# A change to a kernel

A Trainium2 kernel in raw Bass. Each change is traced through the code before it is run; then its result is given, and at the end why.

## The inputs

From the reference program:

~~~python
D_MODEL = 1024
BATCH = 1
SEQ = 256
DEPTH = 2
HEAD_DIM = 64
BLOCK = 128
ROPE_THETA = 10000.0
EPS = 1e-6
A_HEADS = 8
IDX_HEADS = 4
IDX_DIM = 64
TOPK_MAX = 256
B_Q_HEADS = 8
B_KV_HEADS = 2
WINDOW = 128
C_HEADS = 8
A_WIDTH = A_HEADS * HEAD_DIM
B_WIDTH = B_Q_HEADS * HEAD_DIM
B_KV_WIDTH = B_KV_HEADS * HEAD_DIM
C_WIDTH = C_HEADS * HEAD_DIM
SPLIT_SIZES = (
    A_WIDTH, A_WIDTH, A_WIDTH, A_WIDTH,
    IDX_HEADS * IDX_DIM, IDX_DIM, IDX_HEADS,
    B_WIDTH, B_KV_WIDTH, B_KV_WIDTH, B_WIDTH,
    C_WIDTH, C_WIDTH, C_WIDTH, C_WIDTH,
    D_MODEL, D_MODEL, D_MODEL,
)
D_IN = int(sum(SPLIT_SIZES))
SPLIT_OFFSETS = [int(o) for o in np.cumsum(SPLIT_SIZES)[:-1]]
CTX_LEN = 256
GRID_W = 64
N_MIXERS = 4
GROUP_W = D_MODEL // N_MIXERS
D_MIX = GROUP_W * N_MIXERS
HG_DK = 64
HG_DV = 64
HG_HEADS = GROUP_W // HG_DV
HG_CHUNK = 64
GA_HEADS = GROUP_W // HEAD_DIM
GA_KV = GA_HEADS // 2
DF_V = 64
DF_QK = DF_V // 2
DF_HEADS = GROUP_W // DF_V
WN_KV = WN_HEADS // 2
def setup_inputs(seed=0):
    out = dict(first_inputs(seed))
    for name, value in second_inputs(seed + 1).items():
        if name != "x":
            out[name + "_2"] = value
    return out
def setup_inputs(seed=0):
    import zlib
    import numpy as np
    out = dict(_drawn_inputs(seed))
    spreads = {}
    factors = {'norm_g': 8.0,
     'b_ada': 7.13,
     'sinks': 8.0,
     'w_br_a': 3.265,
     'w_br_b': 3.764,
     'final_g': 2.832,
     'ctx_2': 4.631,
     'b_ada_2': 8.0,
     'hg_lb_logits_2': 8.0,
     'hg_norm_g_2': 45.002,
     'ga_q_norm_g_2': 8.0,
     'ga_k_norm_g_2': 22.012,
     'df_lambda_2': 8.0,
     'df_subln_g_2': 64.0,
     'wn_sink_2': 64.0}
    for name, (base, spread) in spreads.items():
        noise = np.random.default_rng([zlib.crc32(name.encode()), seed]).standard_normal(out[name].shape)
        drawn = base * np.exp(spread * noise) if base else spread * noise
        out[name] = __import__('jax').numpy.asarray(drawn.astype(out[name].dtype))
    for name, factor in factors.items():
        out[name] = (out[name] * factor).astype(out[name].dtype)
    return out
~~~

## The kernel

This version passes the check below. Parts that the changes do not touch are left out, as marked.

~~~python
from contextlib import ExitStack
import numpy as np
import concourse.bass as bass
from concourse import mybir
F32 = mybir.dt.float32
U32 = mybir.dt.uint32
ALU = mybir.AluOpType
ACT = mybir.ActivationFunctionType
AX = mybir.AxisListType
P = 128
D = 1024
T = 256
KB = D // P
HD = 64
DEPTH = 2
TOPK = T // 4
RING = 5
BANKS = 3
CONDS = 2
STRIPS = 4
OPS = 3
CREDIT = 2
NEG = -1e30
TAKEN = -3e38
W_SCALE = 4 ** -0.5 * 64 ** -0.5
ALPHA = (2.0 * DEPTH) ** 0.25
LAM_INIT = [0.8 - 0.6 * float(np.exp(-0.3 * l)) for l in range(DEPTH)]
LEVELS = [0, 1, 2, 4, 8, 16, 32, 64, 128]
A_Q, A_K, A_V, A_G, I_Q, I_K, I_W = 0, 512, 1024, 1536, 2048, 2304, 2368
B_Q, B_K, B_V, B_G, C_Q, C_K, C_V, C_G, M_A = 2372, 2884, 3012, 3140, 3652, 4164, 4676, 5188, 5700
H_Q, H_I, H_F, H_B, G_Q, G_K, G_V = 0, 256, 512, 768, 1024, 1280, 1408
F_Q, F_K, F_V, N_Q, N_K, N_V, G_L = 1536, 1792, 2048, 2304, 2560, 2688, 2816
def span(a, n):
    return np.arange(a, a + n)
def pair_heads(n):
    return np.concatenate([span(h * HD, HD) for b in range(n // 2) for h in (b, n // 2 + b)])
class Job:
    def __init__(self, kind, qt, maps, keys, seq=0, layer=0):
        self.kind, self.qt, self.maps, self.keys, self.seq, self.layer = kind, qt, maps, keys, seq, layer
EIGHT = [(b, s) for s in (0, 1) for b in range(4)]
HALVES = [[(b, s) for s in (0, 1) for b in (2 * h, 2 * h + 1)] for h in (0, 1)]
JOBS_ONE = [Job("B", 0, EIGHT, P)] + [Job("B", 1, m, T) for m in HALVES]
JOBS_ONE += [Job("C", b % 2, [(b, 0), (b, 1)], T) for b in range(4)]
JOBS_ONE += [Job("A", 0, EIGHT, P)] + [Job("A", 1, m, T) for m in HALVES]
def jobs_ctx():
    out = [Job(kind, qt, HALVES[0], T, 1) for kind in ("G", "N") for qt in (0, 1)]
    return out + [Job("F", qt, [(b, r) for r in range(4)], T, 1) for qt in (0, 1) for b in (0, 1)]
def jobs_latent(layer):
    out = [Job(kind, qt, [(b, 0), (b, 1)], 2 * T, 0, layer) for kind in ("G", "N") for qt in (0, 1) for b in (0, 1)]
    return out + [Job("F", qt, [(h // 2, 2 * (h % 2)), (h // 2, 2 * (h % 2) + 1)], 2 * T, 0, layer)
                  for qt in (0, 1) for h in range(4)]
def softmaxes(jobs, n):
    return sum(j.kind != "C" for j in jobs[:n])
LEAD = [("iq", 0), ("ik", 0), ("bq", 0), ("bq", 1)]
UNIT_KINDS = ("mva", "mvd", "lead", "proj", "merge", "out", "outa", "outb")
EARLY, LATE = (0, 1, 2, 3, 6, 7), (4, 5)
ONE_PROJ = ("iq", "ik", "bv", "bq", "cq", "ck", "cv", "aq", "ak", "av", "gate", "m")
CARRIED = ("kk", "vv", "ff", "fb", "hi", "fk", "fv")
def has_unit(item):
    return item[0] in UNIT_KINDS
def of_one(sec, item):
    if item[0] == "proj":
        return item[1] in ONE_PROJ
    return item[0] in ("merge", "out") and sec.block == 1 and item[-1] != (1,)
def layer_of(sec, q):
    return q if sec.name == "two0" else sec.layer
def proj_layer(sec, name, q):
    return layer_of(sec, q) if name in CARRIED else 0 if q else sec.layer
def weave(jobs, fill):
    s = []
    def more():
        if fill:
            s.extend(fill.pop(0))
    for n in range(jobs + 2):
        if n < jobs:
            s.append(("logits", n))
            more()
            s.append(("soft", n))
        if n >= 2:
            s.append(("mix", n - 2))
        if 1 <= n <= jobs:
            s.append(("turn", n - 1))
            more()
    return s
def group(tag, g):
    return [("mva", 2 * g, tag), ("mva", 2 * g + 1, tag)]
def modulate(s, at, lag, groups):
    out = []
    for n, item in enumerate(s):
        out.append(item)
        for (tag, g), a in zip(groups, at):
            if a == n:
                out += group(tag, g)
            if a + lag == n:
                out.append(("ada", g, tag))
    return out
def modulate_on_vector(s, at, lags, groups):
    out = []
    for n, item in enumerate(s):
        out.append(item)
        for (tag, g), a in zip(groups, at):
            if n == a[lags[2]]:
                out.append(("col", g, tag))
        for (tag, g), a in zip(groups, at):
            for h in range(2):
                if n == a[lags[h]]:
                    out.append(("mvd", 2 * g + h, tag))
    return out
def proj(name, q=0, i=0):
    return ("proj", name, i, (q,))
def one_start(led):
    s = [("take", 0), ("rot", "iq", 0), ("take", 1), ("rot", "ik", 0), proj("bv"), ("rest", 2), ("take", 2), ("rot", "bq", 0),
         ("dots", 0), ("rest", 3), ("take", 3), ("rot", "bq", 1), ("dots", 1), proj("cq"), proj("cq", 0, 1), proj("ck")]
    s = s if led else [("start",), proj("iq"), proj("ik"), ("rot", "iq", 0), proj("bv"), ("rot", "ik", 0), proj("bq"),
          ("dots", 0), proj("bq", 0, 1), ("rot", "bq", 0), ("dots", 1), proj("cq"), ("rot", "bq", 1),
          proj("cq", 0, 1), proj("ck")]
    fill = [[proj("ck", 0, 1)], [proj("cv")], [proj("cv", 0, 1)],
            [proj("aq")], [proj("aq", 0, 1), ("rot", "aq", 0)], [proj("ak"), ("rot", "aq", 1)],
            [proj("ak", 0, 1), ("rot", "ak", 0)], [proj("av"), ("rot", "ak", 1)], [proj("av", 0, 1)]]
    return s, fill
def heavy(s):
    return [n for n, i in enumerate(s) if i[0] in ("proj", "merge", "out")]
def script_one0():
    s, fill = one_start(True)
    fill += [[proj("gate", 0, i)] for i in range(6)] + [[proj("m", 0, i)] for i in range(4)]
    s += weave(len(JOBS_ONE), fill) + [i for f in fill for i in f]
    s += [("gates",), ("sig", 0)]
    s += [proj("m", 0, i) for i in range(4, 8)] + [("sig", 1), ("merge", 0, 0), ("merge", 0, 1)]
    s += [proj("m", 0, i) for i in range(8, 12)] + [("sig", 2), ("merge", 1, 0), ("merge", 1, 1)]
    s += [("merge", 2, 0), ("merge", 2, 1)] + [("out", i, (0,)) for i in range(4)]
    groups = [("w0", 4), ("w0", 5)] + [("w1", g) for g in range(5)]
    at = heavy(s)
    s = modulate_on_vector(s, [at[7 + 9 * n // 2:] for n in range(len(groups))], (0, 2, 4), groups)
    return s + [("stats",)]
def ctx_scan():
    out = [([("level", 1, LEVELS[i - 2])] if i > 1 else []) + [("prep", 1, m)] for i, m in enumerate(LEVELS)]
    out += [[("level", 1, LEVELS[-2]), ("prep", 1, "khat")], [("level", 1, LEVELS[-1])], [("hout", 1)], [("sq", "h1")]]
    return out + [[("khatT", 1), ("norm", "h1")], [("state", 1)]]
def latent_scan():
    out = [[("prep", 0, 0)]]
    out += [([("level", 0, LEVELS[i - 1])] if i else []) + [("prep", 0, m)] for i, m in enumerate(LEVELS[1:])]
    return out + [[("level", 0, LEVELS[-2]), ("prep", 0, "qc")], [("level", 0, LEVELS[-1])], [], [("hout", 0)], [("sq", "h0")],
                  [("norm", "h0")]]
def script_one1():
    s, fill = one_start(False)
    fill[8].append(("small",))
    fill += [[proj("kk", 1)], [proj("vv", 1)], [proj("gq", 1), ("sq", "gk1")], [proj("gate", 0, 0), ("norm", "gk1")],
             [proj("gate", 0, 1), ("sq", "gq1")], [proj("gate", 0, 2), ("norm", "gq1")], [proj("gate", 0, 3)],
             [proj("gate", 0, 4)], [proj("gate", 0, 5)], [proj("hq", 1)], [proj("ff", 1)], [proj("fb", 1)],
             [proj("hi", 1), proj("nq", 1)], [("gates",), proj("m", 0, 0), ("gap", 1), ("decay", 1), proj("m", 0, 1)]]
    tail = [[proj("m", 0, 2)], [proj("m", 0, 3), ("sig", 0)], [proj("fk", 1)], [proj("fq", 1)], [("merge", 0, 0)], [("merge", 0, 1)],
            [proj("fv", 1)]]
    tail += [[proj("m", 0, i)] for i in range(4, 8)] + [[("sig", 1), ("merge", 1, 0)], [("merge", 1, 1)]]
    tail += [[proj("m", 0, i)] for i in range(8, 12)] + [[("sig", 2), ("merge", 2, 0)], [("merge", 2, 1)]]
    tail += [[("out", i, (0,))] for i in range(4)]
    jobs = JOBS_ONE + jobs_ctx()
    at = len(fill)
    slots = 2 * len(jobs) - at
    fill += [[] for _ in range(slots)]
    for n, items in enumerate(tail):
        fill[at + n * slots // len(tail)] += items
    for h, items in enumerate(ctx_scan()):
        fill[min(at + h, len(fill) - 1)] += items
    s += weave(len(jobs), fill) + [i for f in fill for i in f]
    s = modulate(s, heavy(s)[2::4][:6], 2, [("v0", g) for g in range(6)])
    n = s.index(("ada", 3, "v0")) + 1
    s[n:n] = [("mod", "v0"), ("feed", 1, "v0")]
    s[1:1] = group("w1", 5)
    s.insert(s.index(proj("iq")) + 1, ("ada", 5, "w1"))
    s.insert(s.index(("rot", "iq", 0)) + 1, ("cond",))
    s += [proj("g", 1, 0), ("stats",), proj("g", 1, 1), ("feed", 0, "v0"), ("sq", "f1"), proj("g", 1, 2),
          ("norm", "f1"), proj("g", 1, 3), ("final",)]
    return s
def latent_start(between):
    more = lambda: [between.pop(0)] if between else []
    s = [proj("kk"), proj("vv"), ("rot", "nk", 0), ("sq", "gk0"), proj("gq")] + more()
    s += [("norm", "gk0"), proj("ff"), ("sq", "gq0"), ("rot", "gk", 0)] + more()
    return s + [("norm", "gq0"), proj("fb"), ("rot", "gq", 0), ("decay", 0)] + more()
def lay(fill, start, stop, items):
    pieces = []
    for item in items:
        if isinstance(item, list):
            pieces[-1] += item
        elif has_unit(item):
            pieces += [[("half", item)], [item]]
        else:
            pieces[-1].append(item)
    for n, piece in enumerate(pieces):
        slot = fill[start + n * (stop - start) // len(pieces)]
        if piece[0][0] == "half" or ("half", piece[0]) in slot:
            slot += piece
        else:
            slot[0:0] = piece
def lay_scan(fill, start, step, steps):
    for n, items in enumerate(steps):
        fill[start + int(n * step)] += items
def script_two0():
    out = lambda i: ("out", i, (1,))
    s = [proj("kk"), proj("vv"), ("silu", 1), ("gate", 1, 0), ("gate", 1, 1), ("rot", "nk", 0), ("sq", "gk0"), proj("gq"), ("norm", "gk0"),
         ("sq", "gq0"), proj("ff"), proj("fb"), ("rot", "gk", 0), ("gap", 0), ("norm", "gq0"), ("half", out(0)), ("rot", "gq", 0),
         ("decay", 0), out(0)]
    jobs = jobs_latent(0)
    fill = [[] for _ in range(2 * len(jobs))]
    fill[0] += [proj("hq")]
    lay_scan(fill, 3, 1.4, latent_scan())
    fill[24] += [("silu", 0), ("gate", 0, 0)]
    for h, items in ((22, [("gap", 1)]), (23, [("decay", 1)]), (25, [("prep", 1, "khat")]), (27, [("khatT", 1)]), (29, [("state", 1)])):
        fill[h] += items
    groups = list(enumerate((1, 3, 5, 7)))
    for g, h in groups:
        fill[h] += group("v1", g)
    lay(fill, 1, 24, [proj("nq"), out(1), ("rot", "nq", 0), out(2), out(3), ("mean", 1), proj("fk"), ("var", 1),
                      proj("fq"), ("rot", "fk", 0), ("mod", "v1"), proj("fv"), ("rot", "fq", 0), proj("hi"), ("feed", 1, "v1"), proj("ff", 1),
                      proj("fb", 1), proj("g"), proj("g", 0, 1), proj("g", 0, 2), proj("g", 0, 3)])
    lay(fill, 25, 32, [proj("hi", 1)] + [("outa", i, (0,)) for i in range(3)])
    for g, h in groups:
        fill[h + 1].append(("ada", g, "v1"))
    s += weave(len(jobs), fill)
    s += [("sq", "f0"), ("half", ("outa", 3, (0,))), ("norm", "f0"), ("outa", 3, (0,)), ("gate", 0, 1), proj("vv", 1), ("outb", (0,))]
    return s + [("mean", 0), ("half", proj("kk", 1)), ("var", 0), ("feed", 0, "v1"), proj("kk", 1)]
def script_two1():
    s = [proj("kk"), ("sq", "gk1"), proj("vv"), ("norm", "gk1"), ("rot", "nk", 0), ("sq", "gk0"), proj("gq"), ("norm", "gk0"),
         ("sq", "gq0"), proj("ff"), ("affine", 0, 0), proj("fb"), ("rot", "gk", 0), ("gap", 0), ("norm", "gq0"), ("half", proj("hq")), ("rot", "gq", 0),
         ("decay", 0), proj("hq")]
    jobs = jobs_latent(1)
    fill = [[] for _ in range(2 * len(jobs))]
    lay_scan(fill, 1, 1.34, latent_scan())
    fill[15] += [("silu", 0)]
    fill[20] += [("gate", 0, 0)]
    lay(fill, 0, 20, [proj("nq"), proj("g"), ("rot", "nq", 0), proj("g", 0, 1), proj("fk", 1), proj("fk"), proj("g", 0, 2), ("rot", "fk", 0),
                      proj("fq"), proj("g", 0, 3), ("rot", "fq", 0), proj("hi"), proj("fv"), proj("fv", 1)])
    for g, h in ((4, 19), (5, 21)):
        fill[h] += group("v1", g)
        fill[h + 1].append(("row", g))
    for i in range(4):
        fill[22 + i].append(("flip", i))
    lay(fill, 24, 32, [("outa", i, (0,)) for i in range(3)])
    n = next(h for h, items in enumerate(fill) if ("norm", "h0") in items)
    fill[n].remove(("norm", "h0"))
    fill[n].insert(0, ("norm", "h0"))
    s += weave(len(jobs), fill) + [("sq", "f0"), ("half", ("outa", 3, (0,))), ("norm", "f0"), ("gate", 0, 1), ("outa", 3, (0,))]
    return s + [("outb", (0,)), ("settle", 0), ("settle", 1)]
def last_differential(jobs, seq):
    return max(n for n, j in enumerate(jobs) if j.kind == "F" and j.seq == seq)
def quick(g):
    return [("mve", 2 * g), ("mve", 2 * g + 1)]
PROLOGUE = [("stats",)] + quick(0) + [("ada", 0, "w0")] + quick(2) + [("ada", 2, "w0"), ("lift", 0), ("lead", 0), ("lead", 1)]
PROLOGUE += quick(1) + [("lead", 2), ("ada", 1, "w0")] + quick(3) + [("lead", 3), ("ada", 3, "w0"), ("lift", 1), ("more", 3)]
PROLOGUE += [("rest", 0), ("rest", 1)]
class Section:
    def __init__(self, name, script, block, layer=0, jobs=(), before=None):
        self.name, self.script, self.block, self.layer, self.jobs = name, script, block, layer, jobs
        kinds = [i[0] for i in script]
        n = {}
        self.total = sum(self.events(i) for i in script)
        self.phase = (before.phase + before.total) % BANKS if before else 0
        for b in range(BANKS):
# ... lines 258 to 260 left out
        n["maxed"] = softmaxes(jobs, len(jobs))
        n["rope_done"] = n["shuffled"] = n["sine_done"] = kinds.count("rot")
        n["soft_ready"] = n["sticks_done"] = n["clamped"] = sum(j.kind == "C" for j in jobs)
        n["cond_ready"] = kinds.count("cond") + (name == "prologue")
        n["worked"] = kinds.count("mvd")
        n["rs_ready"] = kinds.count("stats")
        n["u_scaled"] = n["u_ready"] = KB * kinds.count("start") + KB // 2 * kinds.count("lift")
        n["fed"] = KB * kinds.count("feed")
        n["finished"] = kinds.count("final")
        n["dots_ready"] = n["relu_done"] = n["picked"] = kinds.count("dots")
        n["gates_done"] = n["merged_ready"] = kinds.count("gates")
        n["branch_ready"] = 3 * kinds.count("gates")
        n["y_ready"] = kinds.count("gate")
        n["silu_done"] = kinds.count("silu")
        n["sig_done"] = kinds.count("sig")
        n["squares_ready"] = 4 * kinds.count("stats")
        n["centred"] = n["vsquares"] = 4 * kinds.count("mean")
        n["vrs_ready"] = kinds.count("var")
        n["x_scaled"] = n["x_normed"] = KB * kinds.count("affine")
        n["u_part"] = KB * sum(i[0] == "feed" and i[1:] != (1, "v0") for i in script)
        n["sq_done"] = n["nrs_ready"] = n["normed"] = kinds.count("sq")
        n["decay_f"] = n["decay_log"] = n["cums_ready"] = kinds.count("decay")
        n["ops_ready"] = kinds.count("prep")
        n["gaps_ready"] = n["decays_ready"] = sum(i[0] == "prep" and i[2] != 0 for i in script)
        self.per = n
    def events(self, item):
        kind = item[0]
        if kind in ("mva", "mve"):
            return item[1] % 2
        return {"proj": 1, "out": 1, "ada": 1, "stats": 1, "outa": 1, "outb": 4, "col": 1, "row": 1, "flip": 1, "merge": 2, "norm": 1, "level": 2, "khatT": 2, "state": 1,
                "hout": 1, "mean": 1, "var": 1}.get(kind, 0)
    def units(self):
        out = []
        for item in self.script:
            item = item[1] if item[0] == "half" else item
            if has_unit(item) and item not in out:
                out.append(item)
        return out
    def event(self, item):
        e, seen = self.phase, []
        for i in self.script:
            i = i[1] if i[0] == "half" else i
            if i == item:
                return e
            if i not in seen:
                e += self.events(i)
                seen.append(i)
    def readers(self, s, m):
        if m == "khat":
            e = self.event(("khatT", s))
            return [e, e + 1]
        if m == "qc":
            return [self.event(("hout", s))]
        e = self.event(("level", s, m))
        return [e, e + 1]
    def index(self, item):
        return [i for i in self.script if i[0] == item[0]].index(item)
SECTIONS = []
for _args in (("prologue", PROLOGUE, 1), ("one0", script_one0(), 1, 0, JOBS_ONE),
              ("one1", script_one1(), 1, 0, JOBS_ONE + jobs_ctx()),
              ("two0", script_two0(), 2, 0, jobs_latent(0)), ("two1", script_two1(), 2, 1, jobs_latent(1))):
    SECTIONS.append(Section(*_args, before=SECTIONS[-1] if SECTIONS else None))
STARTS = {"rope_done": CREDIT, "normed": 1, "x_normed": 1, "ops_ready": 1}
for _q in ("logits_ready", "exps_done", "probs_ready", "turned", "turns_copied", "mixed", "y_copied"):
    STARTS[_q] = CREDIT
class Walk:
    def __init__(self, eng):
        self.eng = eng
        self.base = dict(STARTS)
        self.links = 0
    def at(self, name, k):
        count = self.base.get(name, 0) + k
        assert count > 0, (name, k)
        return count
    def fills(self, e):
        return self.at(f"full{e % BANKS}", e // BANKS + 1 - (e % BANKS < self.sec.phase))
    def linked(self):
        self.links += 1
        return self.links
    def items(self):
        e, u = self.sec.phase, 0
        self.first, self.begun = {}, {}
        for item in self.sec.script:
            if item in self.begun:
                at = self.begun[item]
                assert e <= at[0] + BANKS, item
                yield item, *at
                continue
            whole = item[1] if item[0] == "half" else item
            assert whole not in self.first, whole
            self.first[whole] = e
            yield item, e, u
            if whole is not item:
                self.begun[whole] = (e, u)
            e += self.sec.events(whole)
            u += has_unit(whole)
    def run(self, body):
        for self.sec in SECTIONS:
            body(self, self.sec)
            for q, c in self.sec.per.items():
                self.base[q] = self.base.get(q, 0) + c
SQUARES = ["ident", "ones", "halves", "nones", "ntri", "firsts"]
SWAPPED = np.concatenate([np.r_[16 * j:16 * j + 16, 32 + 16 * j:48 + 16 * j] for j in range(2)])
def swap_heads(cols):
    return cols.reshape(-1, HD)[:, SWAPPED].reshape(-1)
def signed_sine(angles, near):
    lower = np.arange(P) % (2 * near) < near
    return np.where(lower[:, None], -np.sin(angles), np.sin(angles))
def rope_angles(width, axial):
    tok = np.arange(T, dtype=np.float32)
    if axial:
        inv = (np.float32(10000.0) ** (-np.arange(0, width // 2, 2, dtype=np.float32) / np.float32(width // 2)))
        row, col = np.repeat(np.arange(T // 64, dtype=np.float32), 64), tok % 64
        r, c = row[:, None] * inv, col[:, None] * inv
        ang = np.concatenate([r, r, c, c], axis=1)
    else:
        inv = np.float32(1.0) / (np.float32(10000.0) ** (np.arange(0, width, 2, dtype=np.float32) / np.float32(width)))
        r = tok[:, None] * inv[None, :]
        ang = np.concatenate([r, r], axis=1)
    return np.tile(ang.astype(np.float32).T, (P // width, 1))
def constants():
# ... lines 382 to 397 left out
    late = [np.concatenate([np.zeros((P, T)), f], axis=1) for f in far]
    for m in LEVELS[1:-1]:
        two.append(((i // (2 * m) == j // (2 * m)) & (i // m != j // m)).astype(np.uint32).view(np.float32))
    return [np.ascontiguousarray(np.concatenate([np.asarray(a, np.float32) for a in g], axis=1)) for g in (common, one, two, late)]
ONE_B, ONE_G, ONE_SINK, ONE_COND, ONE_W = 0, 24, 32, 40, 40 + KB * CONDS
TWO_B, TWO_G, TWO_BETA, TWO_LB, TWO_HN, TWO_QN, TWO_KN, TWO_SUB, TWO_SINK, TWO_LAM, TWO_W = (
    0, 24, 32, 40, 44, 45, 46, 47, 48, 52, 180)
def place(layer, q):
    return q if layer == 0 else 1 - q
class Memory:
    def __init__(self, sb, psum):
# ... lines 409 to 417 left out
        self.mean = sb("mean", [P, T])
        self.mods = {tag: sb("mod_" + tag, [P, 24, CONDS]) for tag in ("w0", "w1", "v0", "v1")}
        self.fold = self.mods["w0"][:, 0:2 * KB, :].rearrange("p (i k) c -> p i k c", i=2)
        self.beta = self.mods["w0"][:, 2 * KB:2 * KB + KB // 2, :].rearrange("p a c -> p (a c)")
# ... lines 422 to 435 left out
        REGION = 25984
# ... lines 437 to 440 left out
        def cut(sizes):
            at, out = 0, {}
            for q, n in sizes:
                out[q] = region[:, at:at + n]
                at += n
            assert at <= REGION, at
            return out
# ... lines 448 to 452 left out
        self.one = {q: blocks(a) if q in ("aq", "ak", "iq", "ik", "bq", "cq", "ck", "gate", "m", "y", "product") else a
                    for q, a in r.items()}
        self.one["top"] = self.small[:, 4:12]
        self.one["av"] = r["av"].rearrange("p (t n) -> p t n", t=2)
# ... lines 457 to 468 left out
        latent = {"y": halves(0, 2048), "FG": fg(5120), "ff": halves(11776, 512), "fb": halves(12288, 512), "hq": halves(12800, 512),
                  "hi": tiles(13312), "gq": halves(13824, 512), "nq": halves(14336, 512), "fq": halves(14848, 512),
                  "g": halves(15360, 2048)}
        ctx0 = {"ff": halves(2048, 512), "fb": halves(2560, 512), "hq": halves(3072, 512), "hi": tiles(3584), "g": halves(2048, 2048),
                "gq": halves(4096, 512), "fq": halves(4096, 512), "nq": halves(4608, 512), "FG": fg(5120), "y": halves(23936, 2048)}
        ctx1 = {"ff": halves(23936, 512), "fb": halves(24448, 512), "hi": tiles(24960), "FG": fg(2048)}
        self.of = {(0, 0): latent, (0, 1): latent, (1, 0): ctx0, (1, 1): ctx1}
# ... lines 476 to 480 left out
        self.pair = [region[:, 19840:23936].rearrange("p (s n) -> p s n", s=2), region[:, 17792:21888].rearrange("p (s n) -> p s n", s=2)]
        for (q, l), b in list(self.of.items()):
            b = self.of[q, l] = dict(b)
            n = place(l, q)
            b["gk"], b["nk"] = self.pair[l][:, n, 0:256], self.pair[l][:, n, 256:512]
            b["fk"] = self.pair[l][:, n, 512:1024].rearrange("p (b t) -> p b t", t=T)
            b["gv"] = self.pair[l][:, n, 1024:1280].rearrange("p (k n) -> p k n", n=P)
            b["nv"] = self.pair[l][:, n, 1280:1536].rearrange("p (k n) -> p k n", n=P)
# ... lines 489 to 496 left out
        self.t2 = {"cos64": t[:, 0:256], "sin64": t[:, 256:512],
                   "cos32": t[:, 512:768], "sin32": t[:, 768:1024], "window": [t[:, 1024:1536], t[:, 1536:2048]]}
        self.levels = {m: t[:, 2048 + i * P:2048 + (i + 1) * P].bitcast(U32) for i, m in enumerate(LEVELS[1:-1])}
        self.bank = [psum(f"event{b}", [P, 512]) for b in range(BANKS)]
        self.LG = psum("logits", [P, 1024])
# ... lines 502 to 504 left out
def arrival(w, name, i, q):
    return w.first[("proj", name, i, (q,))]
def wide(ap, n):
    return ap.unsqueeze(1).broadcast_to([P, n, ap.shape[-1]])
def rope_of(sec):
    return [i[1:] for i in sec.script if i[0] == "rot"]
def value_of(mem, job, m, kt):
    b, part = job.maps[m]
# ... lines 513 to 524 left out
def key_of(mem, job, rows, b):
    if job.kind == "B":
        return mem.one["ik"][rows, 1, 0:job.keys]
    if job.kind == "A":
        return mem.one["ak"][rows, b, 0:job.keys]
    at = {"G": 0, "N": 256, "F": 512 + 256 * b}[job.kind]
    pair = mem.pair[job.layer][rows]
    return pair[:, place(job.layer, 1), at:at + 256] if job.seq else pair[:, :, at:at + 256]
def heads_of(job):
    if job.kind == "F":
        return [(m, job.maps[m][1] // 2, 0) for m in range(0, len(job.maps), 2)]
    return [(m, s, b - job.maps[0][0]) for m, (b, s) in enumerate(job.maps)]
def alternate(job):
    order = list(enumerate(job.maps))
    if job.kind == "F":
        return order[0::2] + order[1::2] if len(order) == 4 else order
    half = len(order) // 2
    return [p for pair in zip(order[:half], order[half:]) for p in pair]
def shares_values(job):
    return job.kind in ("B", "G", "N")
def job_blocks(job):
    return [(m * job.keys + kt * P) for m, _, _ in heads_of(job) for kt in range(job.keys // P)]
def program(nc, dram):
    with ExitStack() as ctx:
        mem = Memory(lambda n, s: ctx.enter_context(nc.sbuf_tensor(n, s, F32)),
                     lambda n, s: ctx.enter_context(nc.psum_tensor(n, s, F32)))
# ... lines 551 to 554 left out
        sems = {q: ctx.enter_context(nc.semaphore(q)) for q in names}
        block = ctx.enter_context(nc.Block())
        @block.sync
        def _(eng):
            stream(eng, sems, mem, dram)
        @block.tensor
        def _(eng):
            tensor(eng, sems, mem)
        @block.scalar
        def _(eng):
            scalar(eng, sems, mem, dram)
        @block.vector
        def _(eng):
            vector(eng, sems, mem)
        @block.gpsimd
        def _(eng):
            pool(eng, sems, mem)
def bank_semaphores(sems):
    return [sems[f"full{b}"] for b in range(BANKS)], [sems[f"drained{b}"] for b in range(BANKS)]
def unit_count(sec):
    return sum(map(has_unit, sec.script))
def first_row(sec):
    return sum(unit_count(s) for s in SECTIONS[:SECTIONS.index(sec)])
ROWS = sum(unit_count(s) for s in SECTIONS)
def latest(*events):
    return sorted({e % BANKS: e for e in sorted(events)}.values())
def stream(eng, sems, mem, dram):
# ... lines 582 to 587 left out
    def quick_units(*units):
        for i in units:
            eng.dma_start(mem.quick[:, i, :], dram["quick"][i]).then_inc(sems[f"quick{i}"], 16)
    def ring_units(*units):
        for u in units:
            eng.dma_start(mem.ring[:, u, :], dram["w"][u]).then_inc(sems[f"landed{u}"], 16)
# ... lines 594 to 600 left out
    def body(w, sec):
        units = [(item, w.first[item]) for item, _, _ in w.items() if has_unit(item)]
        units.sort(key=lambda unit: sec.units().index(unit[0]))
        row = first_row(sec)
        for u, (item, e) in enumerate(units):
            n = row + u + RING
            if n < ROWS:
                if item[0] == "lead":
                    eng.wait_ge(sems["lead_full"], item[1] + 1)
                elif item[0] == "mvd":
                    eng.wait_ge(sems["worked"], w.at("worked", sec.index(item) + 1))
                else:
                    last = e if item[0] == "mva" else e + sec.events(item) - 1
                    eng.wait_ge(full[last % BANKS], w.fills(last))
                slot = n % RING
                eng.dma_start(mem.ring[:, slot, :], dram["w"][n]).then_inc(sems[f"landed{slot}"], 16)
            if sec.name == "one0" and u == 20:
                eng.dma_start(mem.fin_g[:, :], dram["final_g"]).then_inc(sems["rest_in"], 16)
                eng.dma_start(mem.x[:, 1, :, :], dram["ctx"]).then_inc(sems["rest_in"], 16)
                eng.dma_start(mem.par2[:, :, :], dram["par2"]).then_inc(sems["rest_in"], 16)
            if sec.name == "one1" and item == ("proj", "gate", 5, (0,)):
                eng.wait_ge(sems["rope_done"], w.at("rope_done", 8))
                eng.wait_ge(sems["maxed"], w.at("maxed", 3))
                eng.dma_start(mem.tables[:, :], dram["two"]).then_inc(sems["tables_in"], 16)
            if sec.name == "two0" and item == ("proj", "vv", 0, (1,)):
                eng.wait_ge(sems["maxed"], w.at("maxed", 8))
                eng.dma_start(mem.tables[:, 1024:2048], dram["late"]).then_inc(sems["tables_in"], 16)
            if sec.name == "two1" and item == ("proj", "ff", 0, (0,)):
                eng.wait_ge(sems["mixed"], w.at("mixed", 0))
                eng.wait_ge(sems["states_in"], DEPTH)
                eng.dma_start(mem.rows_in, dram["rows"]).then_inc(sems["rows_in"], 16)
# ... lines 632 to 637 left out
def tensor(eng, sems, mem):
# ... lines 639 to 643 left out
    def body(w, sec):
        ropes = rope_of(sec)
        preps = [i[1:] for i in sec.script if i[0] == "prep"]
        for item, e, u in w.items():
            halves = (1,) if item in w.begun else (0,) if item[0] == "half" else (0, 1)
# ... lines 649 to 751 left out
            elif kind == "logits":
# ... lines 753 to 773 left out
                else:
                    if job.kind in "AB":
                        eng.wait_ge(sems["rope_done"], w.at("rope_done", 4 if job.kind == "B" else 8))
                    elif n == 0 or sec.jobs[n - 1].kind != job.kind:
                        k = {"G": "gq", "N": "nq", "F": "fq"}[job.kind]
                        if n == 0 and sec.name == "two1":
                            eng.wait_ge(sems["normed"], w.at("normed", sec.index(("sq", "gk1")) + 1))
                        if job.seq == 0:
                            eng.wait_ge(sems["rope_done"], w.at("rope_done", ropes.index((k, 0)) + 1))
# ... lines 783 to 785 left out
                        elif job.kind == "G":
                            eng.wait_ge(sems["normed"], w.at("normed", sec.index(("sq", "gq1")) + 1))
                        else:
                            ev = arrival(w, k, 0, 1)
# ... lines 790 to 806 left out
            elif kind == "turn":
                n, job = item[1], sec.jobs[item[1]]
                eng.wait_ge(sems["probs_ready"], w.at("probs_ready", n + 1))
                S = mem.S[:, n % 2, :]
# ... lines 811 to 824 left out
            elif kind == "mix":
# ... lines 826 to 828 left out
                PT = mem.PT[:, n % 2, :]
# ... lines 830 to 937 left out
            elif kind == "norm":
                width = norm_width(item[1])
                eng.wait_ge(sems["sq_done"], w.at("sq_done", sec.index(("sq", item[1])) + 1))
                eng.wait_ge(drained[e % BANKS], w.fills(e - BANKS))
                mm(mem.bank[e % BANKS][:, 0:width], c["halves"], mem.rs[:, 0:width], start=True, stop=True).then_inc(full[e % BANKS], 1)
# ... lines 943 to 1033 left out
def scalar(eng, sems, mem, dram):
# ... lines 1035 to 1037 left out
    def exps():
        eng.preload_act_table_set("natural_log_exp_and_others")
    def body(w, sec):
# ... lines 1041 to 1046 left out
        for item, e, u in w.items():
# ... lines 1048 to 1128 left out
            elif kind == "logits":
                n, job = item[1], sec.jobs[item[1]]
                eng.wait_ge(sems["turned"], w.at("turned", n - 1))
                S = mem.S[:, n % 2, :]
# ... lines 1133 to 1180 left out
            elif kind == "sq":
                tag, width = item[1], norm_width(item[1])
                eng.wait_ge(sems["normed"], w.at("normed", sqs.index(tag)))
                if tag in ("f0", "f1"):
                    eng.wait_ge(sems["y_copied"], w.at("y_copied", last_differential(sec.jobs, int(tag[1])) + 1))
                act(blocks_of(mem.rs, width), norm_source(mem, sec, tag, ropes), ACT.Square).then_inc(sems["sq_done"], 1)
                eng.wait_ge(sems["sq_done"], w.at("sq_done", sqs.index(tag) + 1))
# ... lines 1188 to 1276 left out
def feed_index(sec, item):
    return [i for i in sec.script if i[0] == "feed" and i[1:] != (1, "v0")].index(item)
def split2(t):
    return t[:, :].rearrange("p (b t) -> p b t", t=T)
def blocks_of(t, width):
    return t[:, 0:width].rearrange("p (b t) -> p b t", t=T)
def norm_width(tag):
    return T if tag[0:2] == "gk" else 2 * T
def sticks(t):
    return t[:, 0:1024].rearrange("p (m n) -> p m n", m=2)[:, :, 0:384]
def has_sink(job):
    return job.kind in ("B", "N")
def mask_of(mem, job):
    if job.kind == "B":
        return mem.t1["swa"][job.qt]
    if job.kind == "A":
        return mem.one["pick"][:, 0:P] if job.qt == 0 else mem.one["pick"][:, P:P + T]
    if job.kind == "N" and job.seq == 0:
        return mem.t2["window"][job.qt]
    return None
def norm_source(mem, sec, tag, ropes):
    name, q = tag[:-1], int(tag[-1])
    if name in ("gk", "gq") and q == 0:
        return blocks_of(mem.raw[:, ropes.index((name, 0)) % 2, :], norm_width(tag))
    if name == "gk":
        return blocks_of(mem.of[1, layer_of(sec, 1)]["gk"], T)
    if name == "gq":
        return mem.of[1, 0]["gq"]
    y = mem.of[q, sec.layer]["y"]
    return y[:, 0:2, :] if name == "h" else y[:, 4:6, :]
def halves_of(a, m):
    v = a.rearrange("p b (n t) -> p b n t", t=2 * m)
    return v[:, :, :, 0:m], v[:, :, :, m:2 * m]
LB, OML, NLAM, QN8, SUBG = 24, 32, 40, 42, 44
def vector(eng, sems, mem):
# ... lines 1312 to 1314 left out
    def small_parameters(w):
        s, par = mem.small, mem.par2
        a0, a1 = par[:, 0, TWO_LB:TWO_LB + 4], par[:, 1, TWO_LB:TWO_LB + 4]
        tt(s[:, 48:52], a0, a1, ALU.max).then_inc(mine, 1)
        eng.wait_ge(mine, w.linked())
        tt(s[:, 0:4], a0, s[:, 48:52], ALU.subtract).then_inc(mine, 1)
# ... lines 1321 to 1358 left out
    def scale_gains(w, layer, a, b):
        stt(out=mem.gs[:, a:b], in0=mem.mods[f"w{layer}"][:, KB + a:KB + b, 0], scalar=1.0,
            in1=mem.par[:, layer, ONE_G + a:ONE_G + b], op0=ALU.add, op1=ALU.mult).then_inc(mine, 1)
        eng.wait_ge(mine, w.linked())
    def centre_rows(w, t):
        stt(out=mem.zt[:, t], in0=mem.xt[:, t], scalar=mem.mid[:, t:t + 1], in1=mem.gain_row,
            op0=ALU.add, op1=ALU.mult).then_inc(mine, 1)
        eng.wait_ge(mine, w.linked())
    def body(w, sec):
# ... lines 1368 to 1371 left out
        soft = clamped = 0
        if sec.name == "one1":
            scale_gains(w, 1, 0, KB)
        for item, e, u in w.items():
# ... lines 1376 to 1397 left out
            elif kind == "col":
# ... lines 1399 to 1401 left out
                tt(mem.mods[tag][:, 4 * g:4 * g + 4, :], bank[:, 0:4 * CONDS].rearrange("p (b n) -> p b n", n=CONDS),
                   mem.par[:, int(tag[1]), at:at + 4].unsqueeze(2).broadcast_to([P, 4, CONDS]), ALU.add).then_inc(drained[e % BANKS], 1)
                eng.wait_ge(drained[e % BANKS], w.fills(e))
            elif kind == "ada":
# ... lines 1406 to 1418 left out
            elif kind in ("start", "lift"):
                half = KB // 2 * item[1] if kind == "lift" else 0
                if kind == "lift":
                    scale_gains(w, 0, half, half + KB // 2)
                eng.wait_ge(sems["rs_ready"], w.at("rs_ready", int(kind == "lift")))
                for k in range(half, half + KB // 2 if kind == "lift" else KB):
                    stt(out=mem.u[:, 0, k, :], in0=mem.x[:, 0, k, :], scalar=mem.gs[:, k:k + 1],
# ... lines 1426 to 1465 left out
            elif kind == "logits":
# ... lines 1467 to 1472 left out
                if mask is None:
                    eng.tensor_reduce(stat[:, 0, 0:nm], mem.LG[:, 0:nm * K].rearrange("p (m k) -> p m k", m=nm),
                                      AX.X, ALU.max).then_inc(mine, 1)
                    eng.wait_ge(mine, w.linked())
                else:
                    for m in range(nm):
# ... lines 1479 to 1481 left out
                        eng.tensor_tensor_reduce(out=logits, in0=logits, in1=mask, scale=1.0, scalar=TAKEN,
                                                 op0=ALU.add, op1=ALU.max, accum_out=stat[:, 0, m:m + 1]).then_inc(mine, 1)
                        eng.wait_ge(mine, w.linked())
                if has_sink(job):
# ... lines 1486 to 1490 left out
                    of = lambda i: stat[:, i, 0:nm].rearrange("p (s b) -> p s b", b=nb)
                    tt(of(0), of(0), sink, ALU.max).then_inc(mine, 1)
                    eng.wait_ge(mine, w.linked())
                    tt(of(4), sink, of(0), ALU.subtract).then_inc(mine, 1)
# ... lines 1495 to 1497 left out
            elif kind == "soft":
                n, job = item[1], sec.jobs[item[1]]
                nm, K, stat = len(job.maps), job.keys, mem.stat[:, n % 2]
                S = mem.S[:, n % 2, :]
                eng.wait_ge(sems["exps_done"], w.at("exps_done", n + 1))
                if job.kind == "C":
                    soft += 1
                    stt(out=sticks(S), in0=sticks(mem.LG if job.qt == 0 else mem.TR), scalar=0.0,
                        in1=sticks(S), op0=ALU.max, op1=ALU.add).then_inc(sems["soft_ready"], 1)
                    eng.wait_ge(sems["soft_ready"], w.at("soft_ready", soft))
                    continue
                if has_sink(job):
# ... lines 1510 to 1818 left out
    def pick_keys(w, qt):
# ... lines 1820 to 1829 left out
        for i in range(TOPK // 8):
            eng.nop(nofuse=True)
            eng.max(top, work if i else score).then_inc(mine, 1)
            eng.wait_ge(mine, w.linked())
            eng.nop(nofuse=True)
# ... lines 1835 to 1846 left out
def pool(eng, sems, mem):
# ... lines 1848 to 1850 left out
    def strict(t):
        v = t[:, 0:1024].rearrange("p (s n) -> p s n", s=4)[:, :, 0:P]
        return eng.affine_select(out=v, in_=v, compare_op=ALU.is_gt, fill=0.0, base=0, pattern=[[0, 4], [1, P]],
                                 channel_multiplier=-1)
    def gap_step(w, sec, p):
# ... lines 1856 to 1862 left out
        F, G = FG[:, 0], FG[:, 1]
# ... lines 1864 to 1889 left out
    def body(w, sec):
        ropes = rope_of(sec)
        preps = [i[1:] for i in sec.script if i[0] == "prep"]
        gap_preps = [p for p in preps if p[1] != 0]
        stick = turned = decays = 0
        for item, e, u in w.items():
            kind = item[0]
            if kind == "rot":
                name, i = item[1:]
                r = ropes.index((name, i))
                width = 256 if name in ("gk", "nk") else 512
                eng.wait_ge(sems["shuffled"], w.at("shuffled", r + 1))
                shape = lambda a: a[:, r % 2, 0:width].rearrange("p (b t) -> p b t", t=T)
                cosine = mem.t1["cos"] if sec.block == 1 else mem.t2["cos32" if name in ("fq", "fk") else "cos64"]
                if r == 0:
                    eng.wait_ge(sems["tables_in"], 16 if sec.block == 1 else 32 if sec.layer == 0 else 48)
                tt(shape(mem.raw), shape(mem.raw), wide(cosine, width // T), ALU.mult).then_inc(mine, 1)
                eng.wait_ge(mine, w.linked())
                if sec.block == 1:
                    dst = mem.one[name][:, 2 * i:2 * i + 2, :]
                else:
                    dst = mem.of[0, sec.layer][name]
                    dst = blocks_of(dst, T) if width == T else dst
                eng.wait_ge(sems["sine_done"], w.at("sine_done", r + 1))
                tt(dst, shape(mem.raw), shape(mem.turned), ALU.add).then_inc(sems["rope_done"], 1)
                eng.wait_ge(sems["rope_done"], w.at("rope_done", r + 1))
            elif kind == "soft" and sec.jobs[item[1]].kind == "C":
                stick += 1
                eng.wait_ge(sems["soft_ready"], w.at("soft_ready", stick))
                eng.nop(nofuse=True)
                strict(mem.S[:, item[1] % 2, :]).then_inc(sems["probs_ready"], 1)
                eng.wait_ge(sems["probs_ready"], w.at("probs_ready", item[1] + 1))
            elif kind == "turn" and sec.jobs[item[1]].kind == "C":
                turned += 1
                eng.wait_ge(sems["sticks_done"], w.at("sticks_done", turned))
                eng.nop(nofuse=True)
                strict(mem.PT[:, item[1] % 2, :]).then_inc(sems["turns_copied"], 1)
                eng.wait_ge(sems["turns_copied"], w.at("turns_copied", item[1] + 1))
            elif kind == "decay":
                decays += 1
            elif kind == "prep":
                s = item[1]
                eng.wait_ge(sems["cums_ready"], w.at("cums_ready", decays))
                at = preps.index(item[1:])
                for p in range(at + (at > 0 and preps[at - 1][0] == s), at + 2):
                    if p < len(preps) and preps[p][0] == s and preps[p][1] != 0:
                        gap_step(w, sec, p)
# ... lines 1937 to 1985 left out
def kernel(**inputs):
# ... lines 1987 to 2012 left out
    dram = {q: nc.dram_tensor("in_" + q, a.shape, F32, kind="ExternalInput").ap() for q, a in arrays.items()}
    dram["out"] = nc.dram_tensor("out", (P, 2, D), F32, kind="ExternalOutput").ap()
# ... lines 2015 to 2018 left out
~~~

## The check

Each version is built for the chip and then run in the instruction-level simulator with its race detector on. The run must end, and the outputs must be finite and agree with the reference within bounds. A version can fail by a data race, a semaphore race, a deadlock, NaN or inf, wrong values, a read of memory that it has not written, or a refusal by the build. The simulator fills memory that was never written with NaN and refuses most reads of bytes that still belong to an earlier tile.

## Change 1, to the kernel above

~~~diff
--- before.py
+++ after.py
@@ -66,21 +66,26 @@
     return q if sec.name == "two0" else sec.layer
 def proj_layer(sec, name, q):
     return layer_of(sec, q) if name in CARRIED else 0 if q else sec.layer
+def beside(items, kinds):
+    return [i for i in items if i[0] in kinds]
 def weave(jobs, fill):
     s = []
     def more():
-        if fill:
-            s.extend(fill.pop(0))
+        return fill.pop(0) if fill else []
     for n in range(jobs + 2):
+        items = []
         if n < jobs:
+            items = more()
             s.append(("logits", n))
-            more()
-            s.append(("soft", n))
+            s += beside(items, ("level",))
         if n >= 2:
             s.append(("mix", n - 2))
+        s += beside(items, ("hout",)) + [i for i in items if i[0] not in ("level", "hout")]
+        if n < jobs:
+            s.append(("soft", n))
         if 1 <= n <= jobs:
             s.append(("turn", n - 1))
-            more()
+            s += more()
     return s
 def group(tag, g):
     return [("mva", 2 * g, tag), ("mva", 2 * g + 1, tag)]
@@ -139,7 +144,7 @@
 def latent_scan():
     out = [[("prep", 0, 0)]]
     out += [([("level", 0, LEVELS[i - 1])] if i else []) + [("prep", 0, m)] for i, m in enumerate(LEVELS[1:])]
-    return out + [[("level", 0, LEVELS[-2]), ("prep", 0, "qc")], [("level", 0, LEVELS[-1])], [], [("hout", 0)], [("sq", "h0")],
+    return out + [[("level", 0, LEVELS[-2]), ("prep", 0, "qc")], [("level", 0, LEVELS[-1])], [("hout", 0)], [("sq", "h0")],
                   [("norm", "h0")]]
 def script_one1():
     s, fill = one_start(False)
@@ -191,9 +196,9 @@
             slot += piece
         else:
             slot[0:0] = piece
-def lay_scan(fill, start, step, steps):
+def lay_scan(fill, start, steps):
     for n, items in enumerate(steps):
-        fill[start + int(n * step)] += items
+        fill[max(start + 2 * (n - 2), 0) if n < 12 else start + n + 6] += items
 def script_two0():
     out = lambda i: ("out", i, (1,))
     s = [proj("kk"), proj("vv"), ("silu", 1), ("gate", 1, 0), ("gate", 1, 1), ("rot", "nk", 0), ("sq", "gk0"), proj("gq"), ("norm", "gk0"),
@@ -202,7 +207,7 @@
     jobs = jobs_latent(0)
     fill = [[] for _ in range(2 * len(jobs))]
     fill[0] += [proj("hq")]
-    lay_scan(fill, 3, 1.4, latent_scan())
+    lay_scan(fill, 3, latent_scan())
     fill[24] += [("silu", 0), ("gate", 0, 0)]
     for h, items in ((22, [("gap", 1)]), (23, [("decay", 1)]), (25, [("prep", 1, "khat")]), (27, [("khatT", 1)]), (29, [("state", 1)])):
         fill[h] += items
@@ -224,7 +229,7 @@
          ("decay", 0), proj("hq")]
     jobs = jobs_latent(1)
     fill = [[] for _ in range(2 * len(jobs))]
-    lay_scan(fill, 1, 1.34, latent_scan())
+    lay_scan(fill, 1, latent_scan())
     fill[15] += [("silu", 0)]
     fill[20] += [("gate", 0, 0)]
     lay(fill, 0, 20, [proj("nq"), proj("g"), ("rot", "nq", 0), proj("g", 0, 1), proj("fk", 1), proj("fk"), proj("g", 0, 2), ("rot", "fk", 0),
~~~

### Trace

1. The hunks, in order.
   - Hunk 1: adds `beside`. `weave` now pops a slot before `logits`, emits its `level` items right after `logits`, then `mix`, then `hout` and the other items, then `soft`. The slot after `turn` is emitted whole, as before. This touches the order of items in one0, one1, two0 and two1, and so the event numbers that choose among the three PSUM `bank` tensors and the `full`/`drained` counts.
   - Hunk 2: `latent_scan` loses its empty step, leaving 14 steps.
   - Hunk 3: `lay_scan` uses slot `max(start + 2 * (n - 2), 0)` for n < 12, else `start + n + 6`.
   - Hunks 4 and 5: the two calls, start 3 in two0 and start 1 in two1.
   - No shape, tensor or engine instruction changes.

2. Does the pop count stay the same? In the old code n = 0 pops fill[0], and each 1 <= n < jobs pops fill[2n-1] and fill[2n]. At n = jobs only the pop after `turn` remains, fill[2·jobs-1]. The new code pops the same indices, because `items = more()` is guarded by `n < jobs` and `s += more()` by the turn test. With 16 latent jobs, all 32 slots are used. The slots hoisted around `mix` are fill[0] and the odd slots 1 to 29.

3. Where do the scan steps land? The steps are: 0 prep 0; 1 prep 1; 2 level 0 + prep 2; 3 level 1 + prep 4; and so on to 9 level 64 + prep "qc"; 10 level 128; 11 hout; 12 sq h0; 13 norm h0.
   - two0 (start 3): slots 0, 1, 3, 5, 7, 9, 11, 13, 15, 17, 19, 21, then 21, 22.
   - two1 (start 1): slots 0, 0, 1, 3, 5, 7, 9, 11, 13, 15, 17, 19, then 19, 20.
   - All levels sit in odd slots, so every one is hoisted before the rest of its slot, and from slot 3 on before `mix` too.

4. Can a level now precede the prep that feeds it? The sequence is still prep 0, prep 1, level 0, prep 2, level 1, prep 4, since each slot's list already has `level` before `prep`. In slot 21, `hout` is emitted before `sq`. The three operand sets of `OPS` therefore see the old order. This closes on `[("level", 0, LEVELS[i - 1])] if i else []) + [("prep", 0, m)]`.

5. Is `hi` present for `hout` in two0? The long `lay` call has 14 units, hence 28 pieces, and piece n goes to slot 1 + n·23//28. `proj("hi")` is pieces 14 and 15, slots 12 and 13. `hout` is at 21. `("gap", 1)` at slot 22 comes after it in the script. Script order holds; the omitted `gap_step` lines are not judged.

6. What does hoisting do to units split in halves? `Walk.items` records `self.begun[whole] = (e, u)` at the half, then adds the unit's events. When the whole item arrives it runs `assert e <= at[0] + BANKS, item` with BANKS = 3. The unit itself takes one event for `out` or `proj`, so only two more may lie between. A hoisted `level` costs 2 (`"level": 2`), and `ada` costs 1.

7. Trip by trip in two0, from the piece formula:
   - pieces 0, 1 (`nq`): both slot 1. The `level`-free slot 1 closes this.
   - pieces 2, 3 (`out(1)`): 2·23//28 = 1 gives slot 2, and 3·23//28 = 2 gives slot 3.
   - pieces 4, 5 (`out(2)`): slots 4 and 5.
   
   For `out(1)`, slot 2 receives `("half", ("out", 1, (1,)))` by append. After both `lay` calls, `for g, h in groups: fill[h + 1].append(("ada", g, "v1"))` adds `("ada", 0, "v1")` to fill[2], since group 0 has h = 1. Fill[2] is thus [half out 1, ada 0].
   
   Slot 3 begins as [level 0, prep 2, mva 2, mva 3]. The piece [out 1, rot nq] goes to its front by `slot[0:0] = piece`, because the half is not in that slot.

8. Is this order changed by `weave`? Old: fill[2] after turn 0, logits 2, then fill[3] with `out` first. With E the event number at the half, e is E+1 after the half and E+2 after `ada`, and the assertion sees E+2 <= E+3. Even a level in that slot would have stood behind `out`.
   
   New, at n = 2: `items` = fill[3], `("logits", 2)`, then `beside(items, ("level",))` emits `("level", 0, 0)`, then `("mix", 0)`, then `out` 1. Events: E+1 after the half, E+2 after `ada`, E+4 after the level; `logits`, `mix`, `soft` and `turn` are absent from the table in `events` and count 0. The assertion compares E+4 with E+3 and is false.

9. Could a different level placement or another branch avoid it? Step 2 of the scan goes to 3 + 2·(2-2) = slot 3 exactly, and the level is in that list. The item test `if item in self.begun` is taken for `("out", 1, (1,))`, since its half came first. Nothing depends on timing: `items()` is a Python generator run by every engine body while the program is being made. `out(2)` repeats it: half in slot 4 followed by `ada` 1, then level 1 hoisted in slot 5, again E+4.

10. Would an earlier section stop first? one0 and one1 contain no `half` items, and their slot reordering moves only `level` and `hout` within a slot. No such assertion applies there. In two1, halves before a hoisted level have no `ada`, and its `row` items are in slots 20 and 22 past the last level at 17. Half + level gives E+3, which is allowed. The later two0 pair in slots 20 and 21 has `hout` between, E+2, also allowed.

11. What does the bound mean? A unit's bank is e % 3. If more than BANKS events pass between its halves, a later event claims the bank that the open unit still holds. Here level 0's second event is E+3, the same bank as E. Such a schedule would be unsound, but the assertion ends program construction before any instruction could run.

12. Weighing. The first certain event is the assertion on `("out", 1, (1,))` in two0, met while the kernel is built. The wait cycle on the shared bank in step 11 could only follow if that check were absent. The forecast is that the kernel's own builder check refuses this version.

Verdict before the run: the build refuses it (chance of passing: 3 in 100).

### Result

The version was refused by the build.

~~~text
AssertionError: ('out', 1, (1,))
  line 637, in stream: w.run(body)
  line 364, in run: body(self, self.sec)
  line 607, in body: units = [(item, w.first[item]) for item, _, _ in w.items() if has_unit(item)]
  line 351, in items: assert e <= at[0] + BANKS, item
~~~

## Trying a fix

Steps 8 and 9 found it: `('out', 1, (1,))` fails `e <= at[0] + BANKS` at E+4, and `out` 2 would follow. A repair can take `ada` from between the halves; adding it before `lay` does so for both, and the hoist stays.

~~~diff
--- before.py
+++ after.py
@@ -215,10 +215,9 @@
     for g, h in groups:
         fill[h] += group("v1", g)
+        fill[h + 1].append(("ada", g, "v1"))
     lay(fill, 1, 24, [proj("nq"), out(1), ("rot", "nq", 0), out(2), out(3), ("mean", 1), proj("fk"), ("var", 1),
                       proj("fq"), ("rot", "fk", 0), ("mod", "v1"), proj("fv"), ("rot", "fq", 0), proj("hi"), ("feed", 1, "v1"), proj("ff", 1),
                       proj("fb", 1), proj("g"), proj("g", 0, 1), proj("g", 0, 2), proj("g", 0, 3)])
     lay(fill, 25, 32, [proj("hi", 1)] + [("outa", i, (0,)) for i in range(3)])
-    for g, h in groups:
-        fill[h + 1].append(("ada", g, "v1"))
     s += weave(len(jobs), fill)
     s += [("sq", "f0"), ("half", ("outa", 3, (0,))), ("norm", "f0"), ("outa", 3, (0,)), ("gate", 0, 1), proj("vv", 1), ("outb", (0,))]
~~~

Slots 2 and 4 become `ada`, then the half; the hoisted level brings the second half to E+3, which the bound allows. Slots 6 and 8 keep their order, because `lay` puts `out` 3 and `fk` in front. Every `ada` still follows its `mva` pair and precedes `("mod", "v1")` in slot 10. The other split units in two0 and two1 reach at most E+3. The remaining risk is a wait or race in left-out lines under the new order of `mix` and `soft`. Chance of passing: 80 in 100.

The patched version deadlocked.

~~~text
DeadlockException: Deadlock detected!
simulate(): machine quiescent with 23 timeline(s) still parked — deadlock:
  Core 0: PE waits for ACT, ACT waits for PE.
  Core 0: PE is stuck at I-5414 (Matmult, kernel.py:862): drained2 (Sem111) is 92 and must be >= 93. ACT I-7121 (Activation, kernel.py:1102) would add 1, but comes 2 instructions after I-7118, where ACT is stuck; 6 more instructions would add to it.
  Core 0: ACT is stuck at I-7118 (Activation, kernel.py:1222): full0 (Sem115) is 93 and must be >= 94. PE I-5455 (Matmult, kernel.py:1019) would add 1, but comes 38 instructions after I-5414, where PE is stuck; 6 more instructions would add to it.
  Core 0: DVE is stuck at I-9944 (TensorCopy, kernel.py:1556): mixed (Sem123) is 54 and must be >= 55. PE I-5417 (Matmult, kernel.py:862) would add 1, but comes 3 instructions after I-5414, where PE is stuck; 7 more
~~~

### A second try, on top of the first

The first fault is gone: the build accepts the order, and a fault it hid shows. With the credit of 2 and 44 jobs before two1, DVE's `mixed` of 54 means mixes 0 to 7 of two1 are done; PE holds in mix 8, the first F job. `lay(fill, 0, 20, ...)` puts the halves of `proj("fv", 1)` in slots 18 and 19. At n = 10 `weave` now emits mix 8 before slot 19's `hout` and `fv`. PE likely waits on `drained2` for those values; ACT, in script order, likely holds at `hout` on `full0` before it drains them. Formerly slot 19 preceded mix 8. The repair must end `fv` by slot 18; stopping `lay` at 19 keeps `weave`. In two0 `fv` ends in slot 11.

~~~diff
--- before.py
+++ after.py
@@ -232,5 +232,5 @@
     fill[15] += [("silu", 0)]
     fill[20] += [("gate", 0, 0)]
-    lay(fill, 0, 20, [proj("nq"), proj("g"), ("rot", "nq", 0), proj("g", 0, 1), proj("fk", 1), proj("fk"), proj("g", 0, 2), ("rot", "fk", 0),
+    lay(fill, 0, 19, [proj("nq"), proj("g"), ("rot", "nq", 0), proj("g", 0, 1), proj("fk", 1), proj("fk"), proj("g", 0, 2), ("rot", "fk", 0),
                       proj("fq"), proj("g", 0, 3), ("rot", "fq", 0), proj("hi"), proj("fv"), proj("fv", 1)])
     for g, h in ((4, 19), (5, 21)):
~~~

The last two of 22 pieces land in slots 17 and 18, so `fv` is drained before mix 8 in the script of every engine. Halves of `fk`, `g` 2 and `fq` now meet a hoisted level in slots 7, 9 and 11, each at E+3, which the bound allows. The risk is a buffer reused about one slot earlier, or an unseen wait after job 8. Rope order and the scan stay. Chance of passing: 82 in 100.

The patched version passed the check.

The run confirms both patches together, though not on a chip; the first alone had lifted the build's refusal. They cure both faults for the check, and the reordering stays. Given up are `ada` between the halves of `out` 1 and 2, and part of the spread in two1: other units move up too, though the deadlock concerned `proj("fv", 1)`. What mix 8 and ACT wait for was guessed, because those lines are left out; the pass agrees with it.

## Why change 1 failed

Two rules decide the case. The first is the code's own: `assert e <= at[0] + BANKS, item`, with BANKS = 3. The passing kernel had the same append of `ada` behind the half. It was protected because the whole slot came out in order, so `out` stood before any `level` and the check saw E+2. With `ada` placed before the half, the level's events are E+1 and E+2, on the two banks other than E's, so the order is cured and the check is not merely silenced.

The second rule is that a job's values have to be projected and drained before its `mix` in the one script that every engine follows. While n < jobs, the new `weave` emits `mix` n - 2 ahead of the non-level items of slot 2n - 1, so the last slot that may hold such a projection becomes 2n - 2. The old order allowed slot 2n - 1.

On a chip. The build refuses this version, so no program exists and nothing reaches a chip.

The trace in hindsight. The forecast of a refusal by the build was right, and step 8 decided it. Step 2 counts `fill[0]` and slot 1 among the slots hoisted around `mix`, but `weave` emits no `mix` at n = 0 or n = 1.

Step 1 records that `mix` now comes before `soft` and ahead of the non-level items of the slot popped before `logits`, but the trace missed what that does in two1. Steps 4 and 5 ask whether `level` and `hout` still follow what feeds them, and no step asks it of `mix`, so the trace did not foresee the deadlock behind the refusal. Step 10's arithmetic for two1 is sound for the assertion, but it settles nothing about values arriving in time. Step 11's account of what would follow without the assertion was not run; the deadlock that showed is a different one. Step 5 leaves the omitted `gap_step` unjudged.

To carry over. When a reordering hoists items out of a slot in a schedule with units split into halves, recount the events from each half to its whole, the unit's own event included, and including items appended after the half in a later loop, against the bound of BANKS. Then check, for each item that moved earlier, `mix` included, that the projections it reads still end before it in every section.
